# A change to a kernel

A Trainium2 kernel in raw Bass. Each change is traced through the code before it is run; then its result is given, and at the end why.

## The inputs

From the reference program:

~~~python
D_MODEL = 1024
BATCH = 1
SEQ = 512
DEPTH = 1
PLE_DIM = 256
MIX_WIDTH = D_MODEL
ATTN_WIDTH = MIX_WIDTH // 2
SGU_WIDTH = MIX_WIDTH - ATTN_WIDTH
HEAD_DIM = 64
N_ATTN_HEADS = ATTN_WIDTH // HEAD_DIM
N_SGU_GROUPS = 4
SGU_GROUP_DIM = SGU_WIDTH // N_SGU_GROUPS
SGU_CHUNK = 128
DILATION_PAIRS = ((128, 1), (512, 4), (2048, 16))
QBLK = 128
D_FF = ((8 * D_MODEL + 3 * 256 - 1) // (3 * 256)) * 256
PROJ_COLS = 3 * ATTN_WIDTH + 2 * SGU_WIDTH
EPS = 1e-6
NEG = -1e30
DEPTH_2 = 2
N_MIXERS = 2
N_A_LAYERS = (DEPTH_2 + 1) // 2
N_B_LAYERS = DEPTH_2 // 2
Q_BLOCK = 128
SB_HEADS = 16
SB_HEAD_DIM = D_MODEL // SB_HEADS
DSA_HEADS = 16
DSA_LATENT = 128
DSA_V_DIM = D_MODEL // DSA_HEADS
IDX_HEADS = 8
IDX_DIM = 64
TOPK_MAX = 256
DSA_IN = DSA_HEADS * DSA_LATENT + DSA_LATENT + IDX_HEADS * IDX_DIM + IDX_DIM + IDX_HEADS
NUM_BUCKETS = 32
MAX_DISTANCE = 128
FFN_DIM = 2816
CONV_W = 3
RMS_EPS = 1e-6
NEG_2 = -1e30
_drawn_inputs = setup_inputs
def setup_inputs(seed=0):
    out = dict(first_inputs(seed))
    for name, value in second_inputs(seed + 1).items():
        if name != "x":
            out[name + "_2"] = value
    return out
def setup_inputs(seed=0):
    import zlib
    import numpy as np
    out = dict(_drawn_inputs(seed))
    spreads = {}
    factors = {'sgu_ln_g': 3.478,
     'sgu_ln_b': 6.822,
     'b_pe_gate': 8.0,
     'ada_b_2': 6.372,
     'norm_mix_2': 6.356,
     'norm_ffn_2': 4.896,
     'dsa_q_norm_2': 8.0,
     'dsa_k_norm_2': 8.0,
     'rel_bias_2': 5.067,
     'ffn_conv_b_2': 8.0}
    for name, (base, spread) in spreads.items():
        noise = np.random.default_rng([zlib.crc32(name.encode()), seed]).standard_normal(out[name].shape)
        drawn = base * np.exp(spread * noise) if base else spread * noise
        out[name] = __import__('jax').numpy.asarray(drawn.astype(out[name].dtype))
    for name, factor in factors.items():
        out[name] = (out[name] * factor).astype(out[name].dtype)
    return out
~~~

## The kernel

This version passes the check below. Parts that the changes do not touch are left out, as marked.

~~~python
from contextlib import ExitStack
import math
import numpy as np
import concourse.bass as bass
from concourse import mybir
F32 = mybir.dt.float32
F32R = mybir.dt.float32r
BF16 = mybir.dt.bfloat16
U32 = mybir.dt.uint32
ACT = mybir.ActivationFunctionType
ALU = mybir.AluOpType
P = 128
S = 512
D = 1024
DC = D // P
TT = S // P
ATT = 512
A_HEADS, A_HD = 8, 64
GROUPS = 4
# ... lines 20 to 24 left out
IDX_HEADS, IDX_DIM = 8, 64
# ... lines 26 to 34 left out
MOD = 6 * DC
SPAN = 640
ADA_STEP = 12
# ... lines 38 to 80 left out
    before = 0
# ... lines 82 to 97 left out
def two_blocks(nc, x_in, p_in, vecs_in, stream_in, ada_in, consts_in, bias_in, onehot_in, rel_in,
# ... lines 99 to 104 left out
    with ctx:
# ... lines 106 to 111 left out
        big = sb("big", [P, 24, S])
        tmp = sb("tmp", [P, 4, S])
        with ExitStack() as first:
            y = sb("y", [P, DC, S], F32, first)
            bias = sb("bias", [P, DC, S], F32, first)
# ... lines 117 to 132 left out
        mods = sb("mods", [P, 2 * MOD])
# ... lines 134 to 137 left out
        neg_max = sb("neg_max", [P, n_stat])
        den = sb("den", [P, n_stat])
        rden = sb("rden", [P, n_stat])
# ... lines 141 to 145 left out
        with ExitStack() as first:
            sgu_g = sb("sgu_g", [P, P], F32, first)
            sgu_b = sb("sgu_b", [P, P], F32, first)
            bs = sb("bs", [P, GROUPS, P], F32, first)
            ws = sb("ws", [P, GROUPS, P], F32, first)
# ... lines 151 to 153 left out
        with ExitStack() as first:
            cond = sb("cond", [P, D], F32, first)
# ... lines 156 to 159 left out
            lat_lo = sb("lat_lo", [P, S], F32R, second)
            ctx.push(second.pop_all())
        bank = [ctx.enter_context(nc.psum_tensor(f"bank{i}", [P, S], F32)) for i in range(6)]
# ... lines 163 to 168 stand in the diff
        neg_suffix = consts[:, 3, :]
        upper = consts[:, 4, :]
        causal = consts[:, 5, :]
# ... lines 172 to 176 left out
        def mod(layer, which, c):
            return mods[:, layer * MOD + which * DC + c:layer * MOD + which * DC + c + 1]
# ... lines 179 to 184 left out
        block_done = sem("block_done")
# ... lines 186 to 197 left out
        rms_ready, inverse_step, rstd_ready = sem("rms_ready"), sem("inverse_step"), sem("rstd_ready")
# ... lines 199 to 203 left out
        mixed_ready, mixed_step, sgu_ready = sem("mixed_ready"), sem("mixed_step"), sem("sgu_ready")
        post_step = sem("post_step")
        silu_ready, conv_base, conv_step, hidden_ready = sem("silu_ready"), sem("conv_base"), sem("conv_step"), sem("hidden_ready")
        cond_ready, ada_done, ada_copied, mods_ready = sem("cond_ready"), sem("ada_done"), sem("ada_copied"), sem("mods_ready")
        ada_landed = [sem(f"ada_landed{j}") for j in range(4)]
# ... lines 209 to 219 left out
        def freed(name, n):
            eng, before = FREED[name]
            if eng == "x":
                return x_ready, X_AT[name] + n
            return banks_free[eng], 4 + before[eng] + n
# ... lines 225 to 232 left out
        def pe_begin(pe, name):
            before = FREED[name][1]
            pe.wait_ge(banks_free["act"], 4 + before["act"])
            pe.wait_ge(banks_free["dve"], 4 + before["dve"])
# ... lines 237 to 252 left out
        def pe_tile_pair(pe, name, j, chunks, high, low, start=True, stop=True, after=None):
            tiles = [(bank[j + n], (START[name] + j + n) % SPLIT) for n in range(2)]
            for n in range(2):
                pe.wait_ge(split_ready, START[name] + 1 + j + n)
                pe.wait_ge(*freed(name, j + n - 3))
            for k in chunks:
# ... lines 259 to 264 left out
                for o, s in tiles:
                    last = stop and k == chunks[-1]
                    m = pe.matmul(o[:], w_hi[:, s, cols], a_lo[:, k, :], start=False, stop=last, skip_group_check=True)
                    if last:
                        m.then_inc(block_done, 1)
                if after is not None:
                    after(k)
        def pe_tiles(pe, name, split=None, norm=None):
# ... lines 273 to 275 left out
            if split == "attn":
                for j in (0, 2):
                    pe_tile_pair(pe, name, j, range(4, 8), lambda k: (hi_ready, SPLIT_AT["sgu"] + k - 3), lambda k: low_done("sgu", k - 4), stop=False)
# ... lines 279 to 283 left out
            elif split == "pre_ffn":
                pe_tile_pair(pe, name, 0, range(DC), lambda k: (hi_ready, SPLIT_AT[split] + k + 1), lambda k: low_done(split, k),
                             after=lambda k: k and pe_sum_group(pe, split, k - 1))
                pe_sum_group(pe, split, DC - 1)
                pe_tile(pe, name, 2, 2)
                pe_spread(pe, split)
                pe_tile(pe, name, 3, 3)
                done = 4
            elif split is not None:
                pe_tile_pair(pe, name, 0, range(B_EARLY + 1 if split == "battn" else 0, DC), lambda k: (hi_ready, SPLIT_AT[split] + k + 1), lambda k: low_done(split, k),
                             start=split != "battn")
# ... lines 295 to 297 left out
            if (n - done) // 4 > 1:
                with pe.Fori(done // 4, n // 4) as r:
                    for j in range(4):
                        pe_tile(pe, name, j, r * 4 + j)
# ... lines 302 to 309 stand in the diff
                    s = (START[name] + i) % SPLIT
                    first = name == "z" and b == 0
                    pe.wait_ge(*((half_ready, 1) if first else (split_ready, START[name] + i + 1)))
                    for t, k2 in ([(t, k2) for k2 in range(2) for t in range(TT)] if first else
# ... lines 314 to 319 stand in the diff
                        hi, lo = w_hi[:, s, k2 * S:(k2 + 1) * S], w_lo[:, s, k2 * S:(k2 + 1) * S]
                        xh, xl = a_hi[:, k, t * P:(t + 1) * P], a_lo[:, k, t * P:(t + 1) * P]
# ... lines 322 to 328 stand in the diff
        def sum_columns(name):
            return (bank[0] if name in ("post_ffn", "mix1") else bank[4])[:, 0:TT]
        def pe_sum_group(pe, name, g):
# ... lines 332 to 340 left out
        def pe_spread_rows(pe):
            for t in range(TT):
                m = pe.matmul(rstd_bank[:, t * P:(t + 1) * P], rms[:, 1, t:t + 1].broadcast_to([P, P]), ident, start=True, stop=True)
            return m
        def pe_spread(pe, name):
            pe.wait_ge(inverse_step, 5 * inverse_index(name) + 5)
            pe_spread_rows(pe).then_inc(rstd_ready, 1)
        def pe_norm(pe, name, first=0):
            for g in range(first, len(NORM_GROUPS[name])):
                pe_sum_group(pe, name, g)
            pe_spread(pe, name)
        def pe_down(pe, name, n, norm=None):
            def chunk(j, i, start=False):
# ... lines 354 to 357 left out
                for c in (4, 5, 6, 7, 0, 1, 2, 3) if start else range(DC):
                    if start and c == 0:
                        pe_begin(pe, {"down1": "pe_proj", "down2": "qi", "down3": "end"}[name])
                    m = pe_three_passes(pe, bank[c][:], w_hi[:, s, c * P:(c + 1) * P], w_lo[:, s, c * P:(c + 1) * P],
                                        hi, lo, start, False, skip_group_check=True)
                    if c == (3 if start else DC - 1):
                        m.then_inc(block_done, 1)
# ... lines 365 to 373 left out
            for c in range(DC):
                for i in last:
# ... lines 376 to 378 left out
                    if c == DC - 1:
                        m.then_inc(block_done, 1)
                if c < DC - 1:
                    m.then_inc(down_done, 1)
                if norm and c in (3, 5, 7):
# ... lines 384 to 390 stand in the diff
        d_sems, d_units = attention("d", D_HEADS)
        index_rows = squares[IDX_DIM:IDX_DIM + IDX_HEADS, 1, :]
        lat_sums = bank[7][:, 0:TT]
# ... lines 394 to 396 left out
        def q_tokens(g, t):
            return big[:, 4 * (g + 1) + t, :] if g < 3 else probs_t[:, t, :]
        def index_buf(n):
# ... lines 400 to 438 stand in the diff
                for side in range(2):
                    o = out_bank(h)[64 * side:64 * side + 64, i * P:(i + 1) * P]
                    m = pe.matmul(o, big[:, 8 + j, (h - 1 + side) * A_HD:(h + side) * A_HD], y[:, (u - 1 + side) % 4, j * P:(j + 1) * P],
# ... lines 442 to 491 stand in the diff
                if step < n:
                    h, i = units[step]
                    cols = P * (i + 1)
                    if step >= 3:
                        pe.wait_ge(sems["masked"], step - 2)
# ... lines 497 to 500 left out
                    masked = mask is not None and i
                    m = pe.matmul(b[:, 0:cols], queries(h, i), keys(h, cols), start=True, stop=not masked)
                    if masked:
                        m = pe.matmul(b[:, 0:cols], ident_b[:], mask(i, cols), start=False, stop=True)
                    m.then_inc(sems["scores"], 1)
                if 3 <= step < n + 3:
                    u = step - 3
                    h, i = units[u]
                    pe.wait_ge(sems["normed"], u + 1)
                    if u >= 2:
                        pe.wait_ge(sems["copied"], u - 1)
                    for j in range(i + 1):
                        m = pe.transpose(bank[(3, 5)[u % 2]][:, j * P:(j + 1) * P], tmp[:, u % 4, j * P:(j + 1) * P], ident)
                    m.then_inc(sems["turned"], 1)
                if step >= 4 and step % 2:
                    u = step - 4
                    h, i = units[u]
                    pe.wait_ge(sems["copied"], u + 1)
# ... lines 519 to 526 left out
        def dve_attention(v, sems, units, tables, base, low=None, scaled=False):
            for step in range(len(units) + 5):
                if low is not None and step >= 5 and units[step - 5][0] % 2 and units[step - 5][1] == TT - 1:
                    low(v, units[step - 5][0] // 2)
                if step < len(units):
# ... lines 532 to 534 left out
                    v.wait_ge(sems["scaled" if scaled else "scores"], u + 1)
                    if u >= 4 and not scaled:
                        v.wait_ge(sems["turned"], u - 3)
                    v.tensor_tensor_reduce(tmp[:, u % 4, 0:cols], (tmp[:, u % 4, :] if scaled else bank[u % 3])[:, 0:cols], tables(h, cols),
                                           -1.0, 3e38, ALU.add, ALU.min, neg_max[:, base + u:base + u + 1]).then_inc(sems["masked"], 1)
# ... lines 540 to 543 left out
                    v.wait_ge(sems["exp"], u + 1)
                    v.reciprocal(rden[:, base + u:base + u + 1], den[:, base + u:base + u + 1]).then_inc(sems["rden"], 1)
                    v.wait_ge(sems["rden"], u + 1)
                    v.tensor_scalar(tmp[:, u % 4, 0:cols], tmp[:, u % 4, 0:cols], rden[:, base + u:base + u + 1], None,
                                    ALU.mult).then_inc(sems["normed"], 1)
        def act_attention(a, sems, units, probs, base, evacuate, scale=None):
            late = scale is not None
            for step in range(len(units) + 3 + late):
# ... lines 552 to 555 left out
                    a.wait_ge(sems["scores"], u + 1)
                    if u >= 4:
                        a.wait_ge(sems["turned"], u - 3)
                    a.activation(tmp[:, u % 4, 0:cols], bank[u % 3][:, 0:cols], ACT.Copy, scale=scale(h, i)).then_inc(sems["scaled"], 1)
                if late <= step < len(units) + late:
# ... lines 561 to 563 left out
                    a.wait_ge(sems["masked"], u + 1)
                    a.activation(tmp[:, u % 4, 0:cols], tmp[:, u % 4, 0:cols], ACT.Exp, bias=neg_max[:, base + u:base + u + 1],
                                 scale=-1.0, accum_out=den[:, base + u:base + u + 1]).then_inc(sems["exp"], 1)
# ... lines 567 to 570 left out
                    a.wait_ge(sems["turned"], u + 1)
                    if u >= 4:
                        a.wait_ge(sems["out"], u - 3)
                    a.activation(probs(u)[:, 0:cols], bank[(3, 5)[u % 2]][:, 0:cols], ACT.Copy).then_inc(sems["copied"], 1)
# ... lines 575 to 581 left out
            sem(f"b_{k}") for k in ("scores", "neg_abs", "exp", "ln", "softplus", "high", "low", "logits", "weights", "out", "evac"))
# ... lines 583 to 606 left out
        def pe_stick(pe):
# ... lines 608 to 634 left out
            def suffixes(c):
                for u in range(B_UNITS):
                    pe.wait_ge(b_lo, B_UNITS * c + max(u + 1, 3))
                    for side in range(2):
                        for j in range(TT):
# ... lines 640 to 642 left out
                            for j2 in range(j, TT):
                                u2, at2 = b_place(side, j2)
                                w = S - P * j2
                                first = at + P * (j2 - j)
# ... lines 647 to 778 left out
        def inverse_index(name):
            return NORM_INDEX[name] + 5 * (name == "ffn1")
        def act_rms(a, name):
            a.wait_ge(inverse_step, 5 * inverse_index(name) + 1)
            a.activation(rms[:, 0, :], inverse_steps(name)[:, 1, :], ACT.Sqrt).then_inc(rms_ready, 1)
# ... lines 784 to 798 left out
        def dve_diag(v, name, add=True, wait=True):
            s = NORM_INDEX[name]
            if add:
                dve_add_squares(v, name)
            v.wait_ge(group_used, GROUP_AT[name] + len(NORM_GROUPS[name]))
            dve_inverse(v, inverse_steps(name), rms, sum_columns(name), P * NORM_CHUNKS[name], (rms_ready, s + 1), inverse_index(name))
            if wait:
                v.wait_ge(rstd_ready, s + 1)
        def dve_add_square(v, name, c):
            g, place, added = square_place(name, c)
            if place:
                v.wait_ge(sq_ready, SQUARE_AT[name] + c + 1)
                if place > 1:
                    v.wait_ge(sq_added, added)
                group = square_sum[:, (GROUP_AT[name] + g) % 2, :]
                v.tensor_tensor(group, group, square_buf(name, added), ALU.add).then_inc(sq_added, 1)
# ... lines 815 to 826 left out
        def write_low(e, sem_done, split, c, shift=None, first=0):
# ... lines 828 to 833 left out
        def dve_scale_split(v, name, split, chunks, srcs, gain, shift=None, first=0):
# ... lines 835 to 912 left out
        def _(pool):
            def split(j, s, b, turn, wait=True, pieces=1):
# ... lines 915 to 967 left out
            for g in range(3):
# ... lines 969 to 971 left out
                pool.wait_ge(inverse_step, 5 * (10 + g) + 5)
# ... lines 973 to 980 left out
        def _(pe):
# ... lines 982 to 984 left out
            pe_token_tiles(pe, "z", split="pre_mix")
# ... lines 986 to 992 left out
            m.then_inc(rel_row, 1)
            pe_tiles(pe, "u")
            pe_tiles(pe, "q")
# ... lines 996 to 1014 stand in the diff
                pe_sum_group(pe, "attn", g)
            pe_tiles(pe, "out1", "attn", norm="post_mix")
# ... lines 1017 to 1022 left out
            pe.wait_ge(inverse_step, 5 * NORM_INDEX["post_ffn"] + 1)
            pe_begin(pe, "pe_proj")
            pe.wait_ge(*low_done("p", 1))
            for b in range(2):
                s = (START["pe_proj"] + b) % SPLIT
                pe.wait_ge(split_ready, START["pe_proj"] + b + 1)
                for t in range(4):
                    pe.wait_ge(*freed("pe_proj", 4 * b + t - 3))
# ... lines 1031 to 1034 left out
                    m.then_inc(*((pe_ready, 1) if t < 3 else (block_done, 1)))
# ... lines 1036 to 1048 left out
            def index_scores(n):
                i, h = 1 + n // IDX_HEADS, n % IDX_HEADS
                cols = P * (i + 1)
                if n == 0:
                    pe.wait_ge(*freed("ki", 1))
# ... lines 1054 to 1138 left out
        def ada_load(a, n, m):
            a.dma_start(y_flat[:, m * D:(m + 1) * D], ada_in[bass.ds(n, 1)].rearrange("o p k -> (o p) k")).then_inc(ada_landed[m], 16)
        def act_conv(a, layer):
            phase = "gu2" if layer == 0 else "gu3"
            a.preload_act_table(ACT.Silu)
            def turn(r, split=False):
                for jj in range(2):
                    a.wait_ge(hidden_ready, layer * FC + jj + 1 + 2 * r)
                    for g in range(2):
# ... lines 1148 to 1150 left out
                        a.activation(tmp[:, n, :], bank[n][:], ACT.Identity, bias=vecs[:, bass.ds(r * 16 + (col + 3), 1)],
                                     scale=vecs[:, bass.ds(r * 16 + (col + 2), 1)]).then_inc(conv_base, 1)
# ... lines 1153 to 1165 left out
        def act_stream_squares(a, name, n, tile_ready, done):
            for c in range(DC):
# ... lines 1168 to 1170 left out
                a.activation(y[:, c, :], b, ACT.Copy).then_inc(done, 1)
        @block.scalar
        def _(a):
# ... lines 1174 to 1178 left out
            for c in range(DC + 1):
                if c < DC:
                    a.wait_ge(x_landed[c * X_PARTS // DC], 16)
                    a.activation(a_hi[:, c, :], x[:, c, :], ACT.Copy, scale=vec("ln_pre_mix", c)).then_inc(hi_ready, 1)
# ... lines 1183 to 1191 left out
            a.dma_start(ws[:], ws_in).then_inc(rows_landed, 16)
            a.dma_start(cond[:], c_in.partition_broadcast(P)).then_inc(cond_landed, 16)
            a.dma_start(bias[:], bias_in).then_inc(bias_landed, 16)
            a.dma_start(big[:, 22:24, :], p_in).then_inc(p_landed, 16)
            a.preload_act_table(ACT.Gelu_apprx_tanh)
            a.wait_ge(first_kept, 1)
            for t in range(TT):
                act_tile(a, "z", t, START["z"] + 3, big[:, 16 + t, :], ACT.Gelu_apprx_tanh, scale=first_rstd[:, t:t + 1])
            a.wait_ge(rstd_ready, NORM_INDEX["pre_mix"] + 1)
            a.activation(first_rows[:], rstd_bank[:], ACT.Copy).then_inc(first_spread, 1)
            a.wait_ge(rel_row, 1)
            for n in range(2):
                a.activation(y_flat[0:D_HEADS, n * (SPAN // 2):(n + 1) * (SPAN // 2)], bank[6 + n][0:D_HEADS, 0:SPAN // 2],
                             ACT.Copy).then_inc(rel_copied, 1)
            a.wait_ge(rel_copied, 2)
            a.dma_start(scratch, y_flat[0:D_HEADS, 0:SPAN]).then_inc(rel_stored, 16)
            for c in range(4):
                a.wait_ge(*freed("u", c + 1))
                a.activation(big[:, 12 + c, :], big[:, 12 + c, :], ACT.Gelu_apprx_tanh).then_inc(gated, 1)
                if c == 0:
                    a.wait_ge(z_step, 33)
# ... lines 1213 to 1228 stand in the diff
            act_rms(a, "attn")
            act_high(a, "attn", 4)
            act_stream_squares(a, "post_mix", 4, lambda c: a.wait_ge(block_done, START["out1"] + c + 1), banks_free["act"])
            act_rms(a, "post_mix")
            for c in range(DC + 1):
                if c < DC:
                    a.wait_ge(*x_done("post_mix", c))
                    a.activation(a_hi[:, c, :], x[:, c, :], ACT.Copy, scale=vec("ln_pre_ffn", c)).then_inc(hi_ready, 1)
                if c:
                    act_square(a, "pre_ffn", c - 1, x[:, c - 1, :])
            act_rms(a, "pre_ffn")
            a.preload_act_table(ACT.Silu)
            a.wait_ge(rstd_ready, NORM_INDEX["pre_ffn"] + 1)
            a.activation(gate_rstd, rstd_bank[:], ACT.Copy).then_inc(rstd_kept, 1)
            def silu_tile(jj, scaled, loads):
                for n in loads:
                    a.wait_ge(ada_done, n[0] - 3)
                    ada_load(a, *n)
                a.wait_ge(banks_free["dve"], scaled)
# ... lines 1248 to 1260 left out
            for k in range(2):
                a.activation(a_hi[:, 6 + k, :], big[:, 22 + k, :], ACT.Copy).then_inc(hi_ready, 1)
            a.wait_ge(ada_done, 2 * MOD)
            act_stream_squares(a, "post_ffn", 8, lambda c: wait_down(a, 0, c), down_taken)
            act_rms(a, "post_ffn")
            def projected(c):
                if c % 4 < 3:
                    a.wait_ge(pe_ready, 3 * (c // 4) + c % 4 + 1)
                else:
                    a.wait_ge(block_done, START["pe_proj"] + c // 4 + 1)
                a.activation(big[:, c, :], bank[c % 4][:], ACT.Copy).then_inc(banks_free["act"], 1)
# ... lines 1272 to 1330 left out
            def token_squares(g, t):
# ... lines 1332 to 1334 left out
                for h in range(4):
                    n = 4 * TT * g + 4 * t + h
                    m = a.activation(tmp[:, t % 2, h * P:(h + 1) * P], q_tokens(g, t)[:, h * P:(h + 1) * P], ACT.Square,
                                     accum_out=q_sums[:, n:n + 1])
# ... lines 1339 to 1351 left out
            a.activation(wi[:].rearrange("p t h -> p (t h)"), bank[4][:, 0:TT * IDX_HEADS], ACT.Copy,
                         scale=IDX_HEADS ** -0.5).then_inc(wi_taken, 1)
# ... lines 1354 to 1384 left out
            for h in range(2):
                if h:
                    q_root(3)
                    a.preload_act_table(ACT.Exp)
                for t in range(TT):
                    if h == 0 or t < 3:
                        a.wait_ge(uv_ready, 4 * h + t + 1)
                    else:
                        a.wait_ge(block_done, START["uv"] + 1)
                    a.activation(big[:, 16 + 2 * t + h, :], bank[t][:], ACT.Copy).then_inc(banks_free["act"], 1)
            def d_evacuate(a, c):
                a.activation(a_hi[:, c, :], bank[6 + c % 2][:], ACT.Copy).then_inc(hi_ready, 1)
            place_queries(3, range(2))
            act_attention(a, d_sems, d_units, lambda u: probs_t[:, u % 4, :], n_stat // 2, d_evacuate)
            act_x_squares(a, "ffn1", "out3")
            act_rms(a, "ffn1")
# ... lines 1401 to 1409 stand in the diff
        def dve_conv(v, layer):
            phase = "gu2" if layer == 0 else "gu3"
            def turn(r, split=False):
                for jj in range(2):
                    for g in range(2):
# ... lines 1415 to 1417 left out
                        v.scalar_tensor_tensor(tmp[:, n, 1:S], bank[n][:, 0:S - 1], vecs[:, bass.ds(r * 16 + (col + 1), 1)],
                                               tmp[:, n, 1:S], ALU.mult, ALU.add).then_inc(conv_step, 1)
                        v.wait_ge(conv_step, layer * 2 * FC + n + 1 + 4 * r)
                        v.scalar_tensor_tensor(tmp[:, n, 2:S], bank[n][:, 0:S - 2], vecs[:, bass.ds(r * 16 + col, 1)],
                                               tmp[:, n, 2:S], ALU.mult, ALU.add).then_inc(banks_free["dve"], 1)
                    counter, value = freed(phase, 2 * jj + 2)
                    v.wait_ge(counter, value + 4 * r)
                    v.wait_ge(silu_ready, FC + layer * FC + jj + 1 + 2 * r)
                    v.tensor_tensor(big[:, bass.ds(r * 2 + jj, 1), :].rearrange("p o s -> p (o s)"), tmp[:, 2 * jj, :],
                                    tmp[:, 2 * jj + 1, :], ALU.mult).then_inc(hidden_ready, 1)
                    if split and jj == 0:
# ... lines 1429 to 1431 left out
            turn(FC // 2 - 1, split=True)
        def dve_residual(v, update, layer, which, ready, n, norm=None):
            slow = n == 4
            for c in range(DC):
# ... lines 1436 to 1438 left out
                v.scalar_tensor_tensor(x[:, c, :], bank[c % n][:], mod(layer, which, c), x[:, c, :], ALU.mult,
                                       ALU.add).then_inc(x_ready, 1)
# ... lines 1441 to 1445 left out
        def _(v):
# ... lines 1447 to 1455 left out
            dve_diag(v, "pre_mix", add=False, wait=False)
# ... lines 1457 to 1459 left out
            def scaled_tile(name, c, dst, factor):
                v.wait_ge(block_done, START[name] + c + 1)
                v.scalar_tensor_tensor(dst, bank[c][:], factor, first_rows[:], ALU.mult, ALU.mult).then_inc(banks_free["dve"], 1)
            def gate_tile(c):
                scaled_tile("u", c, big[:, 12 + c, :], 1.0)
            def query_tile(c):
                scaled_tile("q", c, big[:, c, :], A_HD ** -0.5)
            v.wait_ge(rows_landed, 64)
            v.tensor_tensor(ws[:], ws[:], upper.unsqueeze(1).broadcast_to([P, GROUPS, P]), ALU.mult).then_inc(ws_masked, 1)
            for t in range(TT):
                v.wait_ge(*freed("z", t + 1))
# ... lines 1471 to 1478 left out
            v.tensor_scalar(z_rstd[:], z_mv[:, :, 1], EPS, None, ALU.add).then_inc(z_step, 16)
            v.wait_ge(z_step, 32)
            v.reciprocal(z_rstd[:], z_rstd[:]).then_inc(z_step, 1)
            v.tensor_copy(ident_b[:], ident).then_inc(masks_ready, 1)
# ... lines 1483 to 1487 left out
            for n in range(16):
# ... lines 1489 to 1492 left out
                v.tensor_scalar(zg, zg, z_mv[:, n, 0:1], z_rstd[:, n:n + 1], ALU.subtract, ALU.mult).then_inc(z_normed, 1)
            for t in range(TT):
                zt = big[:, 16 + t, :].rearrange("p (g i) -> p g i", g=GROUPS)
                v.wait_ge(z_normed, 16 + 4 * t + 4)
                v.tensor_tensor(zt, zt, sgu_g[:].unsqueeze(1).broadcast_to([P, GROUPS, P]), ALU.mult).then_inc(z_step, 1)
            for t in range(TT):
# ... lines 1499 to 1521 stand in the diff
            dve_scale_split(v, "sgu", "sgu", 4, lambda c: big[:, 12 + c, :], lambda c: vec("sgu_out_norm", c), first=4)
            dve_diag(v, "attn", add=False)
            dve_scale_split(v, "attn", "attn", 4, lambda c: big[:, c, :], lambda c: vec("attn_out_norm", c))
            dve_diag(v, "post_mix")
            def low_of_unscaled(c):
                v.wait_ge(hi_ready, SPLIT_AT["pre_ffn"] + c + 1)
                v.scalar_tensor_tensor(a_lo[:, c, :], x[:, c, :], vec("ln_pre_ffn", c), f32(a_hi[:, c, :]), ALU.mult,
                                       ALU.subtract).then_inc(lo_ready, 1)
            for c in range(DC):
                if c - 4 in X_POOL:
                    v.wait_ge(*x_done("post_mix", c - 4))
                v.scalar_tensor_tensor(tmp[:, c % 4, :], y[:, c, :], vec("ln_post_mix", c), rstd_bank[:], ALU.mult, ALU.mult).then_inc(post_step, 1)
# ... lines 1534 to 1539 left out
            dve_diag(v, "pre_ffn", add=False, wait=False)
            v.wait_ge(rstd_kept, 1)
            def scale_gate(jj, block):
                v.wait_ge(block_done, block)
                v.tensor_tensor(tmp[:, 2 * jj, :], bank[2 * jj][:], gate_rstd, ALU.mult).then_inc(banks_free["dve"], 1)
            def product(jj, silus, block, scaled, place):
                v.wait_ge(block_done, block)
                v.tensor_tensor(tmp[:, 2 * jj + 1, :], bank[2 * jj + 1][:], gate_rstd, ALU.mult).then_inc(banks_free["dve"], 1)
                v.wait_ge(banks_free["dve"], scaled)
                v.wait_ge(silu_ready, silus)
                v.tensor_tensor(place, tmp[:, 2 * jj, :], tmp[:, 2 * jj + 1, :], ALU.mult).then_inc(hidden_made, 1)
            with v.Fori(0, FC // 4) as r:
                for turn in range(2):
                    for jj in range(2):
                        n = 2 * turn + jj
                        scale_gate(jj, START["gu1"] + 2 * n + 1 + 8 * r)
                        for q in range(3 * n, 3 * n + 3):
                            v.wait_ge(ada_landed[q % 4], r * 48 + 16 * (ADA_STEP // 4 + 1 + q // 4))
# ... lines 1558 to 1562 left out
                v.wait_ge(ada_done, r * ADA_TURN + (ADA_STEP + ADA_TURN))
                v.tensor_copy(mods[:, bass.ds(r * ADA_TURN + ADA_STEP, ADA_TURN)], ada_part[:]).then_inc(ada_copied, 1)
# ... lines 1565 to 1637 left out
            def top_round(n):
                i, turn = 1 + n // (TOPK // 8), n % (TOPK // 8)
                cols = P * (i + 1)
                scores = big[:, 20 + i, 0:cols]
# ... lines 1642 to 1701 left out
    tiles = {"ident": row == col, "ones": np.ones((P, P)), "neg_ones": -np.ones((P, P)),
             "neg_suffix": np.where(row >= col, -1.0, 0.0), "upper": col >= row,
             "causal": np.where(col > row, NEG, 0.0), "strict": np.where(row >= col, NEG, 0.0)}
# ... lines 1705 to 1792 left out
~~~

## The check

Each version is built for the chip and then run in the instruction-level simulator with its race detector on. The run must end, and the outputs must be finite and agree with the reference within bounds. A version can fail by a data race, a semaphore race, a deadlock, NaN or inf, wrong values, a read of memory that it has not written, or a refusal by the build. The simulator fills memory that was never written with NaN and refuses most reads of bytes that still belong to an earlier tile. The race detector takes semaphore waits and drains, with what follows from them, as order. Queue order serves between TensorE's matmuls and transposes, except in the row-tile case below; on another engine it does not order a compute instruction's write after an earlier compute instruction's read, whatever the distance. It also counts as data races, when nothing orders them, two engines on one PSUM bank and 32-partition quadrant, reads included; two matmuls from different row tiles of one tiling mode into one bank and quadrant; and two Pool instructions in which different Q7 cores both read or both write the same 16 partitions, the cores being counted from each operand's start partition. A wait on an engine's compute instruction covers its earlier compute instructions. Most reads of SBUF or PSUM bytes last written under another tensor's name are refused, padding included.

## Change 1, to the kernel above

~~~diff
--- before.py
+++ after.py
@@ -163,6 +163,7 @@
         last_banks = ctx.enter_context(nc.psum_tensor("bank6", [P, 2, S], F32))
         bank += [last_banks[:, i, :] for i in range(2)]
         rstd_bank = bank[5]
+        cond_bank = last_banks[:].rearrange("p n s -> p (n s)")
         ident = consts[:, 0, :]
         ones = consts[:, 1, :]
         neg_ones = consts[:, 2, :]
@@ -302,8 +303,9 @@
                 done = n // 4 * 4
             for i in range(done, n):
                 pe_tile(pe, name, i % 4, i, norm=norm if i == n - 1 else None)
-        def pe_token_tiles(pe, name, halves=1, split=None):
-            pe_begin(pe, name)
+        def pe_token_tiles(pe, name, halves=1, split=None, between=None):
+            if name != "v":
+                pe_begin(pe, name)
             for h in range(halves):
                 for b in range(4):
                     i = 4 * h + b
@@ -314,6 +316,8 @@
                                   [(t, k2) for t in range(TT) for k2 in range(2)]):
                         if h and b == k2 == 0:
                             pe.wait_ge(*freed(name, t + 1))
+                        if name == "v" and b == k2 == 0:
+                            pe.wait_ge(*freed("k", t + 1))
                         if first and k2 and t == 0:
                             pe.wait_ge(split_ready, START[name] + i + 1)
                         k = 2 * b + k2
@@ -322,7 +326,10 @@
                         if split and h == t == 0:
                             pe.wait_ge(*low_done(split, k))
                         m = pe_three_passes(pe, bank[t][:], xh, xl, hi, lo, k == 0, k == DC - 1)
-                    m.then_inc(block_done, 1)
+                        if t == TT - 1 and k2:
+                            m.then_inc(block_done, 1)
+                        if between and k2:
+                            between(pe, 4 * b + t + 1)
                     if name == "z" and b == 2:
                         pe.wait_ge(consts_landed, 16)
                         pe_sum_group(pe, "pre_mix", 0)
@@ -384,7 +391,7 @@
                     pe_sum_group(pe, norm, c // 2 - 1)
         def attention(name, heads):
             sems = {k: sem(f"{name}_{k}") for k in
-                    ("scores", "scaled", "masked", "exp", "rden", "normed", "turned", "copied", "out", "evac")}
+                    ("scores", "scaled", "masked", "exp", "rden", "normed", "turned", "copied", "copied_late", "out", "evac")}
             units = [(2 * pair + side, i) for pair in range(heads // 2) for i in range(TT) for side in range(2)]
             return sems, units
         a_sems, a_units = attention("a", A_HEADS)
@@ -400,39 +407,71 @@
             return probs_t[:, n % 4, :] if n % 8 < 4 else big[:, 12 + n % 4, :]
         def out_bank(h):
             return bank[6 + (h // 2) % 2]
-        A_BANKS, A_NORM, A_TURN, A_COPY = (0, 1, 2, 4), 2, 4, 3
+        A_FIRST = 2 * TT
+        A_BANKS, A_TURN, A_COPY, A_NORM = (0, 1, 2, 4), 4, 3, 2
         def half(h):
             return slice(64 * (h % 2), 64 * (h % 2) + 64)
         def a_weights(u):
             return tmp[:, u % 4, :] if u % 8 < 4 else y[:, 4 + u % 4, :]
+        def a_scores(u):
+            return bank[(4, 6)[u % 2] if u < A_FIRST else A_BANKS[u % 4]]
+        def a_exps(u):
+            return a_scores(u) if u < A_FIRST else a_weights(u)
+        def a_turned(u):
+            return bank[(5, 7 if u < 4 else 3)[u % 2]]
+        def a_copied(u):
+            return (a_sems["copied_late"], u - 3) if 4 <= u < A_FIRST else (a_sems["copied"], u + 1 if u < 4 else u - 3)
+        def pe_scores(pe, first):
+            for u in (first, first + 1):
+                h, i = a_units[u]
+                cols = P * (i + 1)
+                pe.matmul(a_scores(u)[:, 0:cols], big[half(h), h // 2, i * P:(i + 1) * P],
+                          big[half(h), 16 + h // 2, 0:cols], start=True, stop=True).then_inc(a_sems["scores"], 1)
+        def pe_turn(pe, u):
+            pe.wait_ge(a_sems["normed"], u + 1)
+            if u >= 2:
+                pe.wait_ge(*a_copied(u - 2))
+            for j in range(a_units[u][1] + 1):
+                m = pe.transpose(a_turned(u)[:, j * P:(j + 1) * P], a_weights(u)[:, j * P:(j + 1) * P], ident)
+            m.then_inc(a_sems["turned"], 1)
+        def pe_first_pair(pe, p):
+            if p in (3, 7, 10, 13):
+                first = 2 * (3, 7, 10, 13).index(p)
+                if first == 0:
+                    pe.wait_ge(inverse_step, 5 * inverse_index("sgu") + 1)
+                    pe.wait_ge(ada_done, ADA_STEP)
+                    pe.wait_ge(*freed("k", 4))
+                else:
+                    pe.wait_ge(a_sems["normed"], first)
+                pe_scores(pe, first)
+            if p in (10, 14):
+                for u in ((0, 1) if p == 10 else (2, 3)):
+                    pe_turn(pe, u)
         def pe_pairs(pe):
-            sems, units = a_sems, a_units
-            n = len(units)
-            for step in range(n + A_TURN + 2):
+            n = len(a_units)
+            pe_turn(pe, 4)
+            for step in range(A_FIRST, n + A_TURN + 2):
                 if step < n and step % 2 == 0:
-                    for u in (step, step + 1):
-                        h, i = units[u]
-                        cols = P * (i + 1)
-                        if u >= 4:
-                            pe.wait_ge(sems["masked"], u - 3)
-                        pe.matmul(bank[A_BANKS[u % 4]][:, 0:cols], big[half(h), h // 2, i * P:(i + 1) * P],
-                                  big[half(h), 16 + h // 2, 0:cols], start=True, stop=True).then_inc(sems["scores"], 1)
-                if A_TURN <= step < n + A_TURN:
-                    u = step - A_TURN
-                    h, i = units[u]
-                    pe.wait_ge(sems["normed"], u + 1)
-                    if u >= 2:
-                        pe.wait_ge(sems["copied"], u - 1)
-                    for j in range(i + 1):
-                        m = pe.transpose(bank[(3, 5)[u % 2]][:, j * P:(j + 1) * P], a_weights(u)[:, j * P:(j + 1) * P], ident)
-                    m.then_inc(sems["turned"], 1)
+                    if step == A_FIRST:
+                        pe.wait_ge(*freed("v", 2))
+                    elif step == A_FIRST + 2:
+                        pe.wait_ge(a_sems["normed"], A_FIRST)
+                    else:
+                        pe.wait_ge(a_sems["masked"], step - 2)
+                    pe_scores(pe, step)
+                if step == A_FIRST + 1:
+                    pe.wait_ge(*freed("v", 4))
+                    pe.wait_ge(a_sems["normed"], A_FIRST)
+                    pe_outputs(pe, 1)
+                if A_FIRST < step < n + A_TURN:
+                    pe_turn(pe, step - A_TURN)
                 u = step - A_TURN - 2
-                if u >= 0 and u % 2:
+                if u % 2:
                     pe_outputs(pe, u)
         def pe_outputs(pe, u):
             sems, units = a_sems, a_units
             h, i = units[u]
-            pe.wait_ge(sems["copied"], u + 1)
+            pe.wait_ge(*a_copied(u))
             if h >= 4 and i == 0:
                 pe.wait_ge(sems["evac"], h // 2 - 1)
             for j in range(i + 1):
@@ -442,50 +481,67 @@
                                   start=j == 0, stop=j == i)
                     if j == i:
                         m.then_inc(sems["out"], 1)
+        def dve_mask(v, u):
+            h, i = a_units[u]
+            cols = P * (i + 1)
+            v.wait_ge(a_sems["scores"], u + 1)
+            if u >= 8:
+                v.wait_ge(a_sems["turned"], u - 7)
+            v.tensor_tensor_reduce(a_weights(u)[:, 0:cols], a_scores(u)[:, 0:cols], bias[:, h, S - cols:S],
+                                   -1.0, 3e38, ALU.add, ALU.min, neg_max[:, u:u + 1]).then_inc(a_sems["masked"], 1)
+        def dve_norm(v, u):
+            cols = P * (a_units[u][1] + 1)
+            v.wait_ge(a_sems["exp"], u + 1)
+            v.reciprocal(rden[:, u:u + 1], den[:, u:u + 1]).then_inc(a_sems["rden"], 1)
+            v.wait_ge(a_sems["rden"], u + 1)
+            v.tensor_scalar(a_weights(u)[:, 0:cols], a_exps(u)[:, 0:cols], rden[:, u:u + 1], None,
+                            ALU.mult).then_inc(a_sems["normed"], 1)
         def dve_pairs(v):
-            sems, units = a_sems, a_units
-            for step in range(len(units) + A_NORM):
-                if step < len(units):
-                    u = step
-                    h, i = units[u]
-                    cols = P * (i + 1)
-                    v.wait_ge(sems["scores"], u + 1)
-                    if u >= 8:
-                        v.wait_ge(sems["turned"], u - 7)
-                    v.tensor_tensor_reduce(a_weights(u)[:, 0:cols], bank[A_BANKS[u % 4]][:, 0:cols], bias[:, h, S - cols:S],
-                                           -1.0, 3e38, ALU.add, ALU.min, neg_max[:, u:u + 1]).then_inc(sems["masked"], 1)
-                if step >= A_NORM:
-                    u = step - A_NORM
-                    h, i = units[u]
-                    cols = P * (i + 1)
-                    v.wait_ge(sems["exp"], u + 1)
-                    v.reciprocal(rden[:, u:u + 1], den[:, u:u + 1]).then_inc(sems["rden"], 1)
-                    v.wait_ge(sems["rden"], u + 1)
-                    v.tensor_scalar(a_weights(u)[:, 0:cols], a_weights(u)[:, 0:cols], rden[:, u:u + 1], None,
-                                    ALU.mult).then_inc(sems["normed"], 1)
+            n = len(a_units)
+            for u in range(0, A_FIRST, 2):
+                dve_mask(v, u)
+                dve_mask(v, u + 1)
+                dve_norm(v, u)
+                dve_norm(v, u + 1)
+            for step in range(A_FIRST, n + A_NORM):
+                if step < n:
+                    dve_mask(v, step)
+                if step - A_NORM >= A_FIRST:
+                    dve_norm(v, step - A_NORM)
+                for u in {A_FIRST + 1: (4, 5), A_FIRST + 2: (6,), A_FIRST + 3: (7,)}.get(step, ()):
+                    cols = P * (a_units[u][1] + 1)
+                    v.wait_ge(a_sems["turned"], u + 1)
+                    v.wait_ge(a_sems["out"], u - 3)
+                    v.tensor_copy(y[:, u % 4, 0:cols], a_turned(u)[:, 0:cols]).then_inc(a_sems["copied_late"], 1)
+        def act_exp(a, u):
+            cols = P * (a_units[u][1] + 1)
+            a.wait_ge(a_sems["masked"], u + 1)
+            a.activation(a_exps(u)[:, 0:cols], a_weights(u)[:, 0:cols], ACT.Exp, bias=neg_max[:, u:u + 1],
+                         scale=-1.0, accum_out=den[:, u:u + 1]).then_inc(a_sems["exp"], 1)
+        def act_copy(a, u):
+            cols = P * (a_units[u][1] + 1)
+            a.wait_ge(a_sems["turned"], u + 1)
+            if u >= 4:
+                a.wait_ge(a_sems["out"], u - 3)
+            a.activation(y[:, u % 4, 0:cols], a_turned(u)[:, 0:cols], ACT.Copy).then_inc(a_sems["copied"], 1)
+        def act_first_pair(a):
+            for u in range(A_FIRST):
+                act_exp(a, u)
+                if u in (5, 7):
+                    act_copy(a, u - 5)
+                    act_copy(a, u - 4)
         def act_pairs(a):
-            sems, units = a_sems, a_units
-            for step in range(len(units) + A_COPY + 2):
-                if step < len(units):
-                    u = step
-                    h, i = units[u]
-                    cols = P * (i + 1)
-                    a.wait_ge(sems["masked"], u + 1)
-                    a.activation(a_weights(u)[:, 0:cols], a_weights(u)[:, 0:cols], ACT.Exp, bias=neg_max[:, u:u + 1],
-                                 scale=-1.0, accum_out=den[:, u:u + 1]).then_inc(sems["exp"], 1)
-                if A_COPY <= step < len(units) + A_COPY:
-                    u = step - A_COPY
-                    h, i = units[u]
-                    cols = P * (i + 1)
-                    a.wait_ge(sems["turned"], u + 1)
-                    if u >= 4:
-                        a.wait_ge(sems["out"], u - 3)
-                    a.activation(y[:, u % 4, 0:cols], bank[(3, 5)[u % 2]][:, 0:cols], ACT.Copy).then_inc(sems["copied"], 1)
+            n = len(a_units)
+            for step in range(A_FIRST, n + A_COPY + 2):
+                if step < n:
+                    act_exp(a, step)
+                if A_FIRST <= step - A_COPY < n:
+                    act_copy(a, step - A_COPY)
                 u = step - A_COPY - 2
-                if u >= 0 and units[u] == (units[u][0] // 2 * 2 + 1, TT - 1):
-                    c = units[u][0] // 2
-                    a.wait_ge(sems["out"], u + 1)
-                    a.activation(big[:, c, :], bank[6 + c % 2][:], ACT.Copy).then_inc(sems["evac"], 1)
+                if u >= 0 and a_units[u] == (a_units[u][0] // 2 * 2 + 1, TT - 1):
+                    c = a_units[u][0] // 2
+                    a.wait_ge(a_sems["out"], u + 1)
+                    a.activation(big[:, c, :], bank[6 + c % 2][:], ACT.Copy).then_inc(a_sems["evac"], 1)
         def pe_attention(pe, sems, units, queries, keys, values, probs, mask, evacuated, ready=()):
             n = len(units)
             for step in range(n + 4):
@@ -996,19 +1052,17 @@
             pe.wait_ge(z_normed, 2 * 16 + TT)
             pe.wait_ge(ws_masked, 1)
             for g in range(GROUPS):
-                if g == 3:
-                    pe.wait_ge(mixed_step, 1)
+                if g >= 2:
+                    pe.wait_ge(mixed_step, g - 1)
                 for i in range(TT):
-                    m = pe.matmul(bank[5 + g % 3][:, i * P:(i + 1) * P], big[:, 16 + i, g * P:(g + 1) * P], ws[:, g, :],
+                    m = pe.matmul(bank[4 + g % 2][:, i * P:(i + 1) * P], big[:, 16 + i, g * P:(g + 1) * P], ws[:, g, :],
                                   start=True, stop=True)
                 m.then_inc(mixed_ready, 1)
             pe_tiles(pe, "k")
             pe.wait_ge(masks_ready, 5)
-            pe_token_tiles(pe, "v")
+            pe.wait_ge(mixed_step, 4)
             pe_sum_group(pe, "sgu", 0)
-            pe.wait_ge(*freed("v", 4))
-            pe.wait_ge(mixed_step, 4)
-            pe.wait_ge(inverse_step, 5 * inverse_index("sgu") + 1)
+            pe_token_tiles(pe, "v", between=pe_first_pair)
             pe_pairs(pe)
             pe_spread(pe, "sgu")
             for g in range(2):
@@ -1213,16 +1267,23 @@
                     a.activation(z_rstd[:], z_rstd[:], ACT.Sqrt).then_inc(z_std, 1)
             a.wait_ge(cond_landed, 16)
             a.activation(cond[:], cond[:], ACT.Silu).then_inc(cond_ready, 1)
+            a.wait_ge(cond_ready, 1)
+            for n in range(2):
+                a.activation(last_banks[:, n, :], cond[:, n * S:(n + 1) * S], ACT.Copy).then_inc(cond_ready, 1)
             a.wait_ge(rel_stored, 16)
-            for n in range(4):
-                ada_load(a, n, n)
-            for n in range(4, ADA_STEP):
-                a.wait_ge(ada_done, n - 3)
-                ada_load(a, n, n % 4)
+            def load_columns(first, end):
+                for n in range(first, end):
+                    if n >= 4:
+                        a.wait_ge(ada_done, n - 3)
+                    ada_load(a, n, n % 4)
+            load_columns(0, 9)
             act_squares(a, "sgu", [big[:, 12 + c, :] for c in range(4)], lambda c: (sgu_ready, c + 1))
+            load_columns(9, ADA_STEP)
+            act_rms(a, "sgu")
+            a.preload_act_table(ACT.Exp)
+            act_first_pair(a)
             for t in range(TT):
                 act_tile(a, "v", t, START["v"] + 3, big[:, 8 + t, :], scale=first_rstd[:, t:t + 1])
-            act_rms(a, "sgu")
             act_pairs(a)
             act_squares(a, "attn", [big[:, c, :] for c in range(4)], lambda c: (a_sems["evac"], c + 1))
             act_high(a, "sgu", 4, first=4)
@@ -1401,9 +1462,9 @@
             act_high(a, "ffn1", DC, shift=lambda c: mod(1, 3, c))
             act_conv(a, 1)
             act_split_hidden(a, "down3")
-        def dve_ada(v, m, column):
+        def dve_ada(v, m, column, factors=None):
             w = y_flat[:, m * D:(m + 1) * D]
-            v.tensor_tensor_reduce(w, w, cond[:], 1.0, 0.0, ALU.mult, ALU.add, column).then_inc(ada_done, 1)
+            v.tensor_tensor_reduce(w, w, cond[:] if factors is None else factors, 1.0, 0.0, ALU.mult, ALU.add, column).then_inc(ada_done, 1)
         def dve_ada_column(v, n):
             v.wait_ge(ada_landed[n % 4], 16 * (n // 4 + 1))
             dve_ada(v, n % 4, mods[:, n:n + 1])
@@ -1499,23 +1560,43 @@
                 zt = big[:, 16 + t, :].rearrange("p (g i) -> p g i", g=GROUPS)
                 v.wait_ge(z_step, 33 + t + 1)
                 v.tensor_tensor(zt, zt, sgu_b[:].unsqueeze(1).broadcast_to([P, GROUPS, P]), ALU.add).then_inc(z_normed, 1)
-            for c in range(4):
-                query_tile(c)
+            v.wait_ge(cond_ready, 3)
+            def columns(*ns):
+                for n in ns:
+                    v.wait_ge(ada_landed[n % 4], 16 * (n // 4 + 1))
+                    dve_ada(v, n % 4, mods[:, n:n + 1], cond_bank)
+            query_tile(0)
+            columns(0, 1)
+            query_tile(1)
+            columns(2, 3)
+            query_tile(2)
+            columns(4)
+            query_tile(3)
             for g in range(GROUPS):
                 v.wait_ge(mixed_ready, g + 1)
-                v.tensor_tensor(tmp[:, g, :].rearrange("p (t i) -> p t i", t=TT), bank[5 + g % 3][:].rearrange("p (t i) -> p t i", t=TT),
+                v.tensor_tensor(tmp[:, g, :].rearrange("p (t i) -> p t i", t=TT), bank[4 + g % 2][:].rearrange("p (t i) -> p t i", t=TT),
                                 bs[:, g, :].unsqueeze(1).broadcast_to([P, TT, P]), ALU.add).then_inc(mixed_step, 1)
                 v.wait_ge(mixed_step, g + 1)
                 if g == 0:
                     v.wait_ge(gated, 4)
                 v.tensor_tensor(big[:, 12 + g, :], big[:, 12 + g, :], tmp[:, g, :], ALU.mult).then_inc(sgu_ready, 1)
-            v.wait_ge(cond_ready, 1)
-            for n in range(ADA_STEP):
-                if n % 2 == 0 and n < 8:
-                    scaled_tile("k", n // 2, big[:, 16 + n // 2, :], 1.0)
-                dve_ada_column(v, n)
-            dve_diag(v, "sgu", wait=False)
+            def key_tile(c):
+                scaled_tile("k", c, big[:, 16 + c, :], 1.0)
+            columns(5, 6)
+            dve_add_square(v, "sgu", 1)
+            key_tile(0)
+            dve_add_square(v, "sgu", 2)
+            columns(7, 8)
+            dve_add_square(v, "sgu", 3)
+            key_tile(1)
+            columns(9)
+            key_tile(2)
+            columns(10, 11)
+            key_tile(3)
+            dve_diag(v, "sgu", add=False, wait=False)
             v.wait_ge(bias_landed, 16)
+            v.wait_ge(sgu_ready, 4)
+            v.wait_ge(ada_done, ADA_STEP)
             dve_pairs(v)
             dve_add_squares(v, "attn")
             v.wait_ge(rstd_ready, NORM_INDEX["sgu"] + 1)
~~~

### Trace

1. The diff, hunk by hunk.
   - `cond_bank`: a [P, 1024] view of banks 6 and 7.
   - `pe_token_tiles`: no `pe_begin` for "v", a wait on `freed("k", t + 1)` instead; the `block_done` increment moves inside the loop; a `between` hook is added.
   - `attention`: a new semaphore, `copied_late`.
   - Pair helpers: units 0 to 7 use banks 4 and 6 for scores and exps, and banks 5, 7 and 3 for transposes. `pe_pairs`, `dve_pairs` and `act_pairs` start at 8.
   - PE body: the mix uses banks 4 and 5, and the sgu sum comes before "v".
   - ACT body: copies `cond` to banks 6 and 7; reorders loads, squares, `act_rms` and the v tiles.
   - `dve_ada`: optional factors.
   - DVE body: query tiles, ada columns, square adds and key tiles are interleaved.

2. `cond_bank`. ACT waits `cond_ready` 1, then writes banks 6 and 7, raising it to 3. Its earlier reads of those banks (the rel rows) are closed by `a.wait_ge(rel_copied, 2)`, and the PE writes by `rel_row`. DVE waits `cond_ready` 3 and reads w (SBUF) with cond_bank (PSUM). By the Trainium skill's PSUM page a VectorE instruction may take one tensor from PSUM, and this takes one. Both operands are [P, 1024] fp32. The later SBUF `cond` reads are covered by the same wait.

3. Mix banks. g=0 goes to bank 4, g=1 to 5, g=2 to 4 after `mixed_step` 1, g=3 to 5 after 2. DVE reads `4 + g % 2`, so the two sides agree. Old bank-4 content is the pre_mix sum, read by DVE before its `z_normed` increments, on which PE waits. The sgu sum goes into bank 4 after `mixed_step` 4. The columns on DVE touch only 6 and 7 meanwhile.

4. Ada loads. The load for n waits `ada_done` n-3, so column n-4 is finished. Load 8 needs 5, reached by `columns(4)` before the mix reads. Loads 9, 10, 11 need 6, 7, 8 and sit behind the sgu squares. DVE runs columns 5 and 6, add 1, key 0, add 2, columns 7 and 8, add 3, key 1, then column 9. The squares need only `sgu_ready` and the adds, and columns 5 to 8 were loaded before them, so there is no cycle. Key tile 0 needs PE's k tile 0, which needs the q banks freed: done. The adds for c=1,2,3 stand for the dropped `add=True`; the body of `dve_add_squares` is left out, and the printed `dve_add_square` does nothing at place 0.

5. `block_done` in token tiles. With order (t, k2) the last trip is t=3, k2=1; with the "first" order (k2, t) it is the same. The condition holds once per b, on the last matmul. The count and place are unchanged.

6. Skipping `pe_begin` for "v". For b=0, bank t is first written after `freed("k", t + 1)`, the read of k tile t. The ACT bank frees before it belong to z, consumed long before. Closed.

7. PE hook. p = 4b+t+1.
   - p=3 waits `inverse_step` (bank-4 sum read), `ada_done` 12 (banks 6 and 7 free, y free) and `freed("k", 4)` (queries and keys written). Scores 0 and 1 go to banks 4 and 6.
   - p=7 waits normed 2, scores 2 and 3.
   - p=10 waits normed 4, scores 4 and 5, then turns 0 and 1 into banks 5 and 7. Bank 5's mix was read by `mixed_step` 4, and bank 7's cond by `ada_done` 12.
   - p=13 waits normed 6, scores 6 and 7.
   - p=14 turns 2 and 3 after copied 1 and 2.
   The open v groups lie in banks 0 to 3, so no start flag touches them.

8. Does p=3 hang? DVE reaches `dve_diag` after key 3, and all k tiles were issued earlier. `act_rms` follows load 11 and no longer follows the v tiles. No cycle. At p=14 copied 1 comes from ACT after exp 5, which needs scores 5 from p=10. Copies 2 and 3 come after exp 7, which needs scores 7 from p=13. Also free.

9. Sharing of banks 4 and 6. Mask 0 reads 4; exp 0 writes 4 after masked 1 while mask 1 reads 6; norm 0 reads 4 after exp 1 while exp 1 writes 6. Scores 2 overwrite only after normed 2. Each same-bank pair is ordered. ACT writing fp32 to PSUM is legal by the skill's PSUM page.

10. Handover.
   - Turn 4 (bank 5) waits copied 3.
   - Step 8: scores 8 and 9 into banks 0 and 1 after `freed("v", 2)`.
   - Step 9: `freed("v", 4)` and normed 8, then outputs(1) into bank 6, whose last exps DVE has read; turn 5 into bank 3 after copied 4; outputs(3).
   - Step 10: scores 10 and 11 into banks 2 and 4 after normed 8, which also orders row tile 64 in bank 4 after row tile 0. Turn 6 waits late 1.
   - Step 11: turn 7 waits late 2.
   - Step 12: scores wait masked 10, the exact value for unit 9. Turn 8 waits late 3.
   - Step 13: turn 9 waits late 4.

11. DVE copies. At DVE step 9, copies 4 and 5 wait turned 5 and 6 and out 1 and 2; PE step 9 gives them after normed 8, already reached. Step 10: mask 10 needs scores 11, issued before turn 6; copy 6 needs turned 7 and out 3. Step 11: copy 7 needs turned 8 and out 4. out 1 proves y[:,0] read by side 0, so the overwrite is ordered. No circular wait.

12. Copied numbering. Units 0 to 3 raise copied to 4, and unit 8 raises it to 5 = u-3. ACT copy 8 waits out 5, from outputs(5) at PE step 11. ACT step 12 needs turned 10 and out 8, both at PE step 13, which needs normed 10 and late 4, from DVE step 11. Last trips: `range(8, n + 6)` reaches outputs(n-1), and ACT's evacuation reaches u=n-1. Bank 7 for pair 1 starts at step 15, after copied 4.

13. Is y safe? Weights 4 to 7 use y[:,4..7], an ada buffer; DVE waits `ada_done` 12. Copies into y[:,0..3] follow `turned`, behind PE's same wait. Tmp slot 0 is rewritten by mask 8 after turned 1.

14. `first_rstd` is now read by the v tiles after the new `act_rms` and the first `den` and `neg_max` writes. Its allocation is left out; `first_kept` marks a kept value. No printed line makes it an alias.

15. Everything printed closes. The riskiest new access is score 1 and the turn into bank 7 over the cond copy, closed by `pe.wait_ge(ada_done, ADA_STEP)`; the DVE/PE handover at steps 9 to 13 also unwinds. The remaining doubt is left-out placement of small tensors. A pass is expected.

Verdict before the run: it passes the check (chance of passing: 82 in 100).

### Result

The version passed the check. It also gave the right result on a Trainium2 chip.

## Why change 1 passed

A near version deadlocked:

~~~text
DeadlockException: Deadlock detected!
simulate(): machine quiescent with 37 timeline(s) still parked — deadlock:
  Core 0: PE waits for ACT, ACT waits for PE.
  The program has branches, so an instruction said to be still to come may never run.
  Core 0: PE is stuck at I-1694 (Matmult, kernel.py:480): a_copied (Sem205) is 4 and must be >= 6. ACT I-7554 (Activation, kernel.py:526) would add 1, but comes 1 instruction after I-7553, where ACT is stuck; 23 more instructions would add to it.
  Core 0: ACT is stuck at I-7553 (EventSemaphore, just before kernel.py:5
~~~

From that version to this one:

~~~diff
--- before.py
+++ after.py
@@ -472,5 +472,5 @@
             sems, units = a_sems, a_units
             h, i = units[u]
-            pe.wait_ge(sems["copied"], u + 1)
+            pe.wait_ge(*a_copied(u))
             if h >= 4 and i == 0:
                 pe.wait_ge(sems["evac"], h // 2 - 1)
~~~

The break was most likely at the handover, where copies of turned units are counted on two semaphores. ACT copies units 0 to 3 in `act_first_pair`. DVE copies units 4 to 7 and raises `copied_late`. ACT resumes `copied` at unit 8. So `copied` stands at 4 until unit 8, whose copy makes it 5. `a_copied` maps this: `u + 1` below 4, `("copied_late", u - 3)` for 4 to 7, `u - 3` from 8.

The near version kept `pe.wait_ge(sems["copied"], u + 1)` in `pe_outputs`. Outputs(1) and outputs(3) ask for 2 and 4, which are met. Outputs(5), at PE step 11, asks for 6, and the message says `a_copied` is 4 and must be >= 6. The next increment is ACT's copy of unit 8. That copy waits for `turned` 9, from `pe_turn(8)` at PE step 12, and for `out` 5, from outputs(5) itself. Both lie behind the stuck PE; the cut message does not name the wait, and `turned`, waited for first, is likely.

In the passing version outputs(5) waits `copied_late` 2, raised by DVE after `turned` 6 and `out` 2, both given at PE step 9. The deciding rule, that a wait must be reachable by increments not behind it, comes from code and message.

The trace in hindsight. The forecast was right. Step 12 decided it: "Units 0 to 3 raise copied to 4, and unit 8 raises it to 5 = u-3", with outputs(5) releasing ACT's copy of unit 8. It did not quote the wait inside `pe_outputs`, the line the near version gets wrong.

Step 11 is false in "PE step 9 gives them": `turned` 5 comes from `pe_turn(pe, 4)` before the loop. It makes no cycle. Step 1 is false in saying that `dve_pairs` starts at 8: it first masks and norms units 0 to 7 in `for u in range(0, A_FIRST, 2)`, and only its second loop starts at 8.

Step 4 rested on the left-out `dve_add_squares` and step 14 on the left-out allocation; the pass settles both for this check.

To carry over. When a pipeline's copies move partly to another engine with its own semaphore, recompute every consumer's threshold per unit, and check that the increment it needs does not wait on work queued behind that consumer.
